# A change to a kernel

A Trainium2 kernel in Tile. Each change is traced through the code before it is run; then its result is given, and at the end why.

## The reference

~~~python
import jax, jax.numpy as jnp
from jax import lax
import numpy as np
D_MODEL = 1024
BATCH = 1
SEQ = 1024
DEPTH = 1
CHUNK = 64
EPS = 1e-6
N_BRANCH = 2
CONV_DIM = D_MODEL
CONV_WIDTH = 3
SSM_EXPAND = 2
D_SSM = SSM_EXPAND * D_MODEL
SSM_HEAD_DIM = 64
SSM_HEADS = D_SSM // SSM_HEAD_DIM
SSM_GROUPS = 8
SSM_STATE = 128
SSM_CONV_WIDTH = 4
SSM_CONV_DIM = D_SSM + 2 * SSM_GROUPS * SSM_STATE
DT_MIN = 1e-3
DT_MAX = 1e-1
D_FF = 4 * D_MODEL
N_MOD = 6
kernel_name = "hybrid_shortconv_ssd_gated_trunk"
def proj_sizes():
    return (N_BRANCH * D_MODEL,
            CONV_DIM, CONV_DIM, CONV_DIM,
            D_SSM,
            SSM_CONV_DIM,
            SSM_HEADS)
def rms_norm(x, w):
    xf = x.astype(jnp.float32)
    y = xf * lax.rsqrt(jnp.mean(xf * xf, axis=-1, keepdims=True) + EPS)
    return (y * w.astype(jnp.float32)).astype(x.dtype)
def causal_depthwise_conv(x, w):
    k = w.shape[0]
    return lax.conv_general_dilated(
        x, w[:, None, :].astype(x.dtype), window_strides=(1,), padding=((k - 1, 0),),
        dimension_numbers=('NWC', 'WIO', 'NWC'), feature_group_count=x.shape[-1])
def ssd_scan(x, a, b, c):
    bsz, seqlen, h, p = x.shape
    g, n = b.shape[-2:]
    r = h // g
    nc = seqlen // CHUNK
    def to_chunks(t):
        return jnp.moveaxis(t.reshape(bsz, nc, CHUNK, *t.shape[2:]), 1, 0)
    xs = (to_chunks(x.reshape(bsz, seqlen, g, r, p)),
          to_chunks(a.reshape(bsz, seqlen, g, r)),
          to_chunks(b), to_chunks(c))
    tril = jnp.tril(jnp.ones((CHUNK, CHUNK), dtype=bool))[None, :, :, None, None]
    def step(state, inp):
        xq, aq, bq, cq = inp
        a_cum = jnp.cumsum(aq, axis=1)
        seg = a_cum[:, :, None] - a_cum[:, None, :]
        decay = jnp.exp(jnp.where(tril, seg, -jnp.inf))
        scores = jnp.einsum('btgn,bsgn->btsg', cq, bq)
        y_diag = jnp.einsum('btsg,btsgr,bsgrp->btgrp', scores, decay, xq)
        y_off = jnp.einsum('btgn,bgrpn->btgrp', cq, state) * jnp.exp(a_cum)[..., None]
        to_end = jnp.exp(a_cum[:, -1:] - a_cum)
        new_state = (state * jnp.exp(a_cum[:, -1])[..., None, None]
                     + jnp.einsum('bsgn,bsgr,bsgrp->bgrpn', bq, to_end, xq))
        return new_state, y_diag + y_off
    state0 = jnp.zeros((bsz, g, r, p, n), jnp.float32)
    _, y = lax.scan(step, state0, xs)
    return jnp.moveaxis(y, 0, 1).reshape(bsz, seqlen, h, p)
def mixer_sublayer(u, w_in, conv_w, ssm_conv_w, ssm_conv_b, dt_bias, a_log, d_skip,
                   ssm_norm_w, w_conv_out, w_ssm_out, w_o):
    bsz, seqlen, _ = u.shape
    proj = u @ w_in
    split_at = [int(v) for v in np.cumsum(proj_sizes())[:-1]]
    gl, cb, cc, cx, z, xbc, dt = jnp.split(proj, split_at, axis=-1)
    y_conv = cb * causal_depthwise_conv(cc * cx, conv_w)
    p_conv = y_conv @ w_conv_out
    xbc = jax.nn.silu(causal_depthwise_conv(xbc, ssm_conv_w) + ssm_conv_b.astype(xbc.dtype))
    xbc = xbc.astype(jnp.float32)
    xs, bs, cs = jnp.split(xbc, [D_SSM, D_SSM + SSM_GROUPS * SSM_STATE], axis=-1)
    xs = xs.reshape(bsz, seqlen, SSM_HEADS, SSM_HEAD_DIM)
    bs = bs.reshape(bsz, seqlen, SSM_GROUPS, SSM_STATE)
    cs = cs.reshape(bsz, seqlen, SSM_GROUPS, SSM_STATE)
    dt = jax.nn.softplus(dt.astype(jnp.float32) + dt_bias.astype(jnp.float32))
    a = -jnp.exp(a_log.astype(jnp.float32))
    y = ssd_scan(xs * dt[..., None], dt * a, bs, cs)
    y = y + d_skip.astype(jnp.float32)[:, None] * xs
    y = y.reshape(bsz, seqlen, D_SSM) * jax.nn.silu(z.astype(jnp.float32))
    yg = y.reshape(bsz, seqlen, SSM_GROUPS, D_SSM // SSM_GROUPS)
    yg = yg * lax.rsqrt(jnp.mean(yg * yg, axis=-1, keepdims=True) + EPS)
    y = (yg.reshape(bsz, seqlen, D_SSM) * ssm_norm_w.astype(jnp.float32)).astype(u.dtype)
    p_ssm = y @ w_ssm_out
    g_conv, g_ssm = jnp.split(jax.nn.sigmoid(gl), 2, axis=-1)
    merged = g_conv * p_conv + g_ssm * p_ssm
    return merged @ w_o
def setup_inputs(seed: int = 0) -> dict:
    key = jax.random.key(seed)
    ks = jax.random.split(key, 24)
    d_proj = sum(proj_sizes())
    f32 = jnp.float32
    def nrm(k, shape, scale):
        return jax.random.normal(k, shape, f32) * scale
    dt0 = jnp.exp(jax.random.uniform(ks[10], (DEPTH, SSM_HEADS), f32,
                                     np.log(DT_MIN), np.log(DT_MAX)))
    dt_bias = dt0 + jnp.log(-jnp.expm1(-dt0))
    return {
        "x": nrm(ks[0], (BATCH, SEQ, D_MODEL), 1.0),
        "c": nrm(ks[1], (BATCH, D_MODEL), 1.0),
        "w_ada": nrm(ks[2], (DEPTH, D_MODEL, N_MOD * D_MODEL), 0.5 * D_MODEL ** -0.5),
        "b_ada": nrm(ks[3], (DEPTH, N_MOD * D_MODEL), 0.02),
        "ln1": 1.0 + nrm(ks[4], (DEPTH, D_MODEL), 0.1),
        "ln2": 1.0 + nrm(ks[5], (DEPTH, D_MODEL), 0.1),
        "w_in": nrm(ks[6], (DEPTH, D_MODEL, d_proj), D_MODEL ** -0.5),
        "conv_w": nrm(ks[7], (DEPTH, CONV_WIDTH, CONV_DIM), CONV_WIDTH ** -0.5),
        "ssm_conv_w": nrm(ks[8], (DEPTH, SSM_CONV_WIDTH, SSM_CONV_DIM), SSM_CONV_WIDTH ** -0.5),
        "ssm_conv_b": nrm(ks[9], (DEPTH, SSM_CONV_DIM), 0.01),
        "dt_bias": dt_bias,
        "a_log": jnp.log(jax.random.uniform(ks[11], (DEPTH, SSM_HEADS), f32, 1.0, 16.0)),
        "d_skip": 1.0 + nrm(ks[12], (DEPTH, SSM_HEADS), 0.1),
        "ssm_norm_w": 1.0 + nrm(ks[13], (DEPTH, D_SSM), 0.1),
        "w_conv_out": nrm(ks[14], (DEPTH, CONV_DIM, D_MODEL), CONV_DIM ** -0.5),
        "w_ssm_out": nrm(ks[15], (DEPTH, D_SSM, D_MODEL), D_SSM ** -0.5),
        "w_o": nrm(ks[16], (DEPTH, D_MODEL, D_MODEL), D_MODEL ** -0.5),
        "w_up": nrm(ks[17], (DEPTH, D_MODEL, D_FF), D_MODEL ** -0.5),
        "w_down": nrm(ks[18], (DEPTH, D_FF, D_MODEL), D_FF ** -0.5),
        "final_norm": 1.0 + nrm(ks[19], (D_MODEL,), 0.1),
    }
def reference(x, c, w_ada, b_ada, ln1, ln2, w_in, conv_w, ssm_conv_w, ssm_conv_b,
              dt_bias, a_log, d_skip, ssm_norm_w, w_conv_out, w_ssm_out, w_o,
              w_up, w_down, final_norm):
    bsz = x.shape[0]
    c_act = jax.nn.silu(c)
    for i in range(DEPTH):
        mod = (c_act @ w_ada[i] + b_ada[i]).reshape(bsz, N_MOD, D_MODEL)[:, :, None, :]
        shift1, scale1, gate1 = mod[:, 0], mod[:, 1], mod[:, 2]
        shift2, scale2, gate2 = mod[:, 3], mod[:, 4], mod[:, 5]
        u = rms_norm(x, ln1[i]) * (1.0 + scale1) + shift1
        mix = mixer_sublayer(u, w_in[i], conv_w[i], ssm_conv_w[i], ssm_conv_b[i], dt_bias[i],
                             a_log[i], d_skip[i], ssm_norm_w[i], w_conv_out[i],
                             w_ssm_out[i], w_o[i])
        x = x + gate1 * mix
        u2 = rms_norm(x, ln2[i]) * (1.0 + scale2) + shift2
        hid = jnp.square(jax.nn.relu(u2 @ w_up[i]))
        x = x + gate2 * (hid @ w_down[i])
    return rms_norm(x, final_norm)
_drawn_inputs = setup_inputs
def setup_inputs(seed=0):
    import zlib
    import numpy as np
    out = dict(_drawn_inputs(seed))
    spreads = {}
    factors = {'ssm_conv_b': 8.0, 'd_skip': 7.332, 'ssm_norm_w': 3.407}
    for name, (base, spread) in spreads.items():
        noise = np.random.default_rng([zlib.crc32(name.encode()), seed]).standard_normal(out[name].shape)
        drawn = base * np.exp(spread * noise) if base else spread * noise
        out[name] = __import__('jax').numpy.asarray(drawn.astype(out[name].dtype))
    for name, factor in factors.items():
        out[name] = (out[name] * factor).astype(out[name].dtype)
    return out
~~~

## The kernel

This version passes the check below. Parts that the changes do not touch are left out, as marked.

~~~python
import concourse.bass as bass
import concourse.tile as tile
from concourse import mybir
from concourse.masks import make_identity, make_upper_triangular
F32 = mybir.dt.float32
F32R = mybir.dt.float32r
I32 = mybir.dt.int32
AF = mybir.ActivationFunctionType
ALU = mybir.AluOpType
PSUM = bass.MemoryType.PSUM
DRAM = bass.MemoryType.DRAM
P = 128
T = 1024
H = 512
KT = 8
NH = 32
NG = 8
NC_ = 8
# ... lines 19 to 24 stand in the diff
SCW = CONVW + 24
SCB = SCW + 128
SNW = SCB + 32
BADA = SNW + 16
DSK = BADA + 48
NPAR = DSK + 16
def hybrid_trunk(tc, xT, par, hrows, crow, wada1, wada2, win, wdt, wco, wso, wo, wup, wdn, out):
    nc = tc.nc
    pe, act, dve, pool, sp = nc.tensor, nc.scalar, nc.vector, nc.gpsimd, nc.sync
    def tt(o, a, b, op, eng=dve):
        return eng.tensor_tensor(out=o, in0=a, in1=b, op=op)
    def stt(o, a, s, b, op0, op1):
        return dve.scalar_tensor_tensor(out=o, in0=a, scalar=s, in1=b, op0=op0, op1=op1)
    def tsc(o, a, s1, s2, op0, op1, eng=dve):
        return eng.tensor_scalar(out=o, in0=a, scalar1=s1, scalar2=s2, op0=op0, op1=op1)
    hs = [slice(0, H), slice(H, T)]
    cp = tc.alloc_tile_pool(name="const", bufs=1)
    wp = tc.alloc_tile_pool(name="weights", bufs=4)
    dp = tc.alloc_tile_pool(name="scratch", bufs=1, space=DRAM)
    cp2 = tc.alloc_tile_pool(name="const2", bufs=1, side="right")
    mm = tc.alloc_tile_pool(name="mm", bufs=4, space=PSUM)
    prm = cp.tile([P, NPAR], F32, name="prm")
    ident = cp.tile([P, P], F32, name="ident")
    tri = cp.tile([P, P], F32, name="tri")
    ones = cp.tile([P, P], F32, name="ones")
    onec = cp.tile([P, P], F32R, name="onec")
    mcol = cp.tile([P, 48], F32, name="mcol")
    s1c = cp.tile([P, 8], F32, name="s1c")
# ... lines 53 to 58 stand in the diff
    y_d = dp.tile([16, P, T], F32, name="y_d")
    ac_d = dp.tile([NH, T], F32, name="ac_d")
    ssq_d = dp.tile([NG, T], F32, name="ssq_d")
# ... lines 62 to 67 stand in the diff
        return raw
    def load_w(src, raw=None, eng=dve):
        if raw is None:
            raw = load_raw(src)
        hi = wp.tile([P, T], F32R, name="whi")
        act.copy(hi, raw)
        lo = wp.tile([P, T], F32R, name="wlo")
        tt(lo, raw, hi.bitcast(F32), ALU.subtract, eng=eng)
        return hi, lo
    def split(hi, lo, src):
        act.copy(hi, src)
        tt(lo, src, hi.bitcast(F32), ALU.subtract)
    def shift_split(hi, lo, src, col):
        act.activation(hi, src, AF.Identity, bias=col)
        stt(lo, src, col, hi.bitcast(F32), ALU.add, ALU.subtract)
    def mm3(outs, wh, wl, xh, xl, start, stop):
        for o, h_, l_ in zip(outs, xh, xl):
            pe.matmul(o, lhsT=wh, rhs=h_, start=start, stop=False)
            pe.matmul(o, lhsT=wh, rhs=l_, start=False, stop=False)
        for o, h_ in zip(outs, xh):
            pe.matmul(o, lhsT=wl, rhs=h_, start=False, stop=stop)
    def proj(w, xh, xl, nk=KT, base=0, halves=(0, 1), width=H):
        wh, wl = w
        ps = [mm.tile([P, H], F32, name="mm")[:, :width] for _ in halves]
        for k in range(nk):
            c0 = base + k * P
# ... lines 94 to 99 stand in the diff
        k1, k2 = hs
        def prod(o, w, i, x, first, last):
            for k in range(4):
                s_ = slice(i * H + k * P, i * H + k * P + P)
                for j, (l_, r_) in enumerate(((w[0], x[k][0]), (w[0], x[k][1]), (w[1], x[k][0]))):
                    pe.matmul(o, lhsT=l_[:, s_], rhs=r_, start=first and k == j == 0, stop=k == 3 and j == 2,
                              skip_group_check=True)
        def wsplit(src, n=T):
            hi = wp.tile([P, T], F32R, name="whi")[:, :n]
# ... lines 109 to 112 left out
        wa = wsplit(r0)
# ... lines 114 to 150 left out
        for _ in range(3):
# ... lines 152 to 155 left out
    class Stats:
        def __init__(self, tp, pp, eng, nsum, tag=0, width=H):
            self.tp, self.pp, self.eng, self.nsum, self.tag, self.w = tp, pp, eng, nsum, tag, width
            self.n = 0
        def cols(self, sq, first, last):
            if first:
                self.st = self.pp.tile([P, H], F32, name="st")
            for j in range(self.w // P):
                pe.matmul(self.st[:, j:j + 1], lhsT=sq[:, j * P:j * P + P], rhs=ones[:, 0:1],
                          start=first and j == 0, stop=last, skip_group_check=True)
        def add(self, src):
            n, self.n = self.n, self.n + 1
            acc = self.nsum and n == 0
            s_ = self.tp.tile([P, H], F32, name="sacc" if acc else f"ssq{self.tag}", bufs=2)[:, :self.w]
            act.activation(s_, src, AF.Square)
            if acc:
                self.acc = s_
            elif n < self.nsum:
                self.last_add = tt(self.acc, self.acc, s_, ALU.add, eng=self.eng)
                if n == self.nsum - 1:
                    self.cols(self.acc, True, n == 7)
            else:
                self.cols(s_, n == 0, n == 7)
            if n == 7:
                st = self.st
                nb = self.w // P
                r = rsqrt_eps(self.tp, st[:, 0:nb], 1.0 / T, [P, nb], "nst")
                dg = self.tp.tile([P, 4, P], F32, name="sdg", bufs=1)[:, 0:nb, :]
                self.dg = tt(dg, ident.unsqueeze(1).broadcast_to([P, nb, P]), r.unsqueeze(2).broadcast_to([P, nb, P]), ALU.mult)
                self.rb = self.pp.tile([P, H], F32, name="st")[:, :self.w]
                pe.matmul(self.rb, lhsT=ones, rhs=dg.rearrange("p j t -> p (j t)"), start=True, stop=True)
    up = tc.alloc_tile_pool(name="u", bufs=1, side="right")
    uh = [[up.tile([P, H], F32R, name=f"uh{k}{h}") for h in (0, 1)] for k in range(KT)]
    ul = [[up.tile([P, H], F32R, name=f"ul{k}{h}") for h in (0, 1)] for k in range(KT)]
    d0 = tc.alloc_tile_pool(name="dtc", bufs=1, side="right")
    dt_t = d0.tile([P, NC_, NH], F32, name="dt_t")
    de_t = d0.tile([P, NC_, NH], F32, name="de_t")
# ... lines 193 to 360 stand in the diff
    def xbc_tile(win_i, ci, dst):
        ps = proj(load_w(win[win_i]), uh, ul)
        raw = p2t.tile([P, T + 3], F32, name="raw")
        pool.memset(raw[:, 0:3], 0.0)
# ... lines 365 to 378 stand in the diff
        b = gtile(g)
        xbc_tile(b + 0, 2 * g, xs[:, 0, :])
# ... lines 381 to 393 stand in the diff
            acb = p2.tile([P, 4, P], F32, name="acb")
            sp.dma_start(acb, ac_d[4 * g:4 * g + 4, cs].partition_broadcast(P))
            A = psA.tile([P, 512], F32, name="A")
            pe.matmul(A[:, 0:P], lhsT=bf[:, cs], rhs=cf[:, cs], start=True, stop=True)
            pe.transpose(A[:, 128:256], xs[:, 0, cs], ident)
            pe.transpose(A[:, 256:384], xs[:, 1, cs], ident)
            pe.transpose(A[:, 384:512], bf[:, cs], ident)
            smk = p2.tile([P, P], F32, name="smk")
            tt(smk, A[:, 0:P], tri, ALU.mult)
            xd = p2.tile([P, 4, 64], F32, name="xd")
            xq = A[:, 128:384].rearrange("p (r k) -> p r k", r=4)
            tt(xd, xq, dt_t[:, c, 4 * g:4 * g + 4].unsqueeze(2).broadcast_to([P, 4, 64]), ALU.mult)
            if c < NC_ - 1:
                bt = p2.tile([P, P], F32, name="bt")
                act.copy(bt, A[:, 384:512])
                xe = p2.tile([P, 4, 64], F32, name="xe")
                tt(xe, xq, de_t[:, c, 4 * g:4 * g + 4].unsqueeze(2).broadcast_to([P, 4, 64]), ALU.mult)
# ... lines 411 to 418 stand in the diff
                o = 64 * (r % 2)
                pe.matmul(Bk[o:o + 64, P * (r // 2):P * (r // 2) + P], lhsT=xd[:, r, :], rhs=seg[:, r, :],
                          start=True, stop=True, skip_group_check=True)
            ydv = Bk[:, 0:256].rearrange("p (q t) -> p q t", q=2)
            if c > 0:
                for q in (0, 1):
                    pe.matmul(Bk[:, 256 + P * q:256 + P * q + P],
                              lhsT=state[:, 2 * q:2 * q + 2, :].rearrange("p r k -> p (r k)"),
                              rhs=cf[:, cs], start=True, stop=True, skip_group_check=True)
# ... lines 428 to 433 left out
                src = t1
            else:
                src = ydv
# ... lines 437 to 439 left out
            if c < NC_ - 1:
                C = psC.tile([P, H], F32, name="C")[:, 0:256]
                pe.matmul(C, lhsT=bt, rhs=xe.rearrange("p r k -> p (r k)"), start=True, stop=True)
                ns = p2.tile([P, 4, 64], F32, name="state")
                cv = C.rearrange("p (r k) -> p r k", r=4)
                if c == 0:
                    dve.tensor_copy(ns, cv)
                else:
# ... lines 448 to 461 stand in the diff
            pe.matmul(ps, lhsT=onec, rhs=sql, start=False, stop=True)
            act.copy(row, ps[0:1, :])
            act.dma_start(ssq_d[g:g + 1, hs[h]], row)
    cur = proj_group(0)
    for g in range(NG):
        ssd_group(g, *cur)
        if g < NG - 1:
            cur = proj_group(g + 1)
    for p_ in (psC, psB, psA, p2t, p2, p2g[1], p2g[0]):
# ... lines 471 to 479 stand in the diff
        for h in (0, 1):
            act.copy(ccs[:, hs[h]], cps[h])
# ... lines 482 to 498 stand in the diff
    tsc(r, r, 0.5, None, ALU.mult, ALU.bypass)
    act.dma_start(rst_d.rearrange("g (c t) -> (g c) t", t=P), r)
    p3.release()
    d0.release()
    up.release()
    sl = tc.alloc_tile_pool(name="slots", bufs=17, side="right", reuse_waits="tile")
    p4 = tc.alloc_tile_pool(name="p4", bufs=2, side="right", reuse_waits="tile")
    at = [[None, None] for _ in range(8)]
# ... lines 507 to 509 left out
        ps = proj(load_w(wco[f]), ych, ycl)
# ... lines 511 to 514 left out
    for p_ in reversed(ycp):
# ... lines 516 to 518 left out
    yp = [tc.alloc_tile_pool(name=f"yp{i}", bufs=1, reuse_waits="tile") for i in range(7)]
# ... lines 520 to 524 left out
                rb_ = p4.tile([P, T], F32, name="rb")
# ... lines 526 to 547 left out
    for p_ in reversed(yp):
        p_.release()
    p4.release()
    xp = tc.alloc_tile_pool(name="x1", bufs=1, reuse_waits="tile")
    p6 = tc.alloc_tile_pool(name="p6", bufs=2, reuse_waits="tile")
    tp = tc.alloc_tile_pool(name="tops", bufs=1, side="right", reuse_waits="tile")
    pst = tc.alloc_tile_pool(name="pst", bufs=2, space=PSUM)
    x1 = [[None, None] for _ in range(8)]
    u2 = [[None, None] for _ in range(8)]
    for h in (0, 1):
        st = Stats(p6, pst, pool, 7)
        for f in range(8):
            x_ = xp.tile([P, H], F32, name=f"x{f}{h}")
# ... lines 561 to 566 left out
        for k in range(8):
            x_ = x1[k][h]
            stt(x_, x_, s2c[:, k:k + 1], st.rb, ALU.mult, ALU.mult)
            u2[k][h] = [sl.tile([P, H], F32R, name=f"s{h}") for _ in (0, 1)]
            shift_split(*u2[k][h], x_, mcol[:, 24 + k:25 + k])
    u2h, u2l = [[[u2[k][h][i] for h in (0, 1)] for k in range(8)] for i in (0, 1)]
    ws = [load_w(wup[i]) for i in range(4)]
    for h in (0, 1):
        for i in range(4):
            ps, = proj(ws[i], u2h, u2l, halves=(h,))
            r = p6.tile([P, H], F32, name="hid0", bufs=3)
# ... lines 578 to 603 stand in the diff
            act.activation(r, src, AF.Relu)
            act.activation(r, r, AF.Square)
        strassen_pair(pe_, wup[f], wup[f + 1], X, up_evac)
        for i in (0, 1):
            pool.dma_start(hid_d[f + i], hid[i])
    pe_.release()
    tp.release()
    sl.release()
    xp = tc.alloc_tile_pool(name="x2", bufs=1, reuse_waits="tile")
    p7 = tc.alloc_tile_pool(name="p7", bufs=2, reuse_waits="tile")
    x1 = [[xp.tile([P, H], F32, name=f"y{f}{h}") for h in (0, 1)] for f in range(8)]
# ... lines 615 to 623 stand in the diff
        hl = [[t[:, 1, hs[0]], t[:, 1, hs[1]]] for t in hid]
        if b < 7:
            for f in range(8):
                if f % 2 == 0:
                    w = load_w(wdn[b, f // 2])
                if b == 0:
                    for h in (0, 1):
                        sp.dma_start(x1[f][h], x1_d[f, :, hs[h]])
# ... lines 632 to 634 left out
        else:
            ws = [load_w(wdn[b, i]) for i in range(4)]
            for t0, tw, onpool in PARTS:
                h, o = t0 // H, t0 % H
                win_ = slice(o, o + tw)
                st = Stats(p7, pst, pool, 6, width=tw)
                xs_ = [x1[f][h][:, win_] for f in range(8)]
                for f in range(8):
# ... lines 643 to 645 left out
                    st.add(xs_[f])
                    if f in onpool:
                        act.mul(xs_[f], xs_[f], prm[:, FNORM + f:FNORM + f + 1])
                rbs_ = p7.tile([P, H], F32, name="ut")[:, :tw]
                act.copy(rbs_, st.rb)
                for f in range(8):
                    if f in onpool:
                        tt(xs_[f], xs_[f], rbs_, ALU.mult, eng=pool)
# ... lines 654 to 660 stand in the diff
    import concourse.bacc as bacc
    from concourse.bass_utils import run_bass_kernel_spmd
    a = {k: np.asarray(v) for k, v in inputs.items()}
    D = 1024
    def cols(v):
        v = np.asarray(v)
        return v.reshape(-1, P).T
    def tiles(w, kt=KT):
# ... lines 669 to 675 left out
    wada = a["w_ada"][0]
    bada = a["b_ada"][0]
    w_in = a["w_in"][0]
    par = np.concatenate([
# ... lines 680 to 702 left out
        "win": tiles(np.concatenate(order, axis=1)),
# ... lines 704 to 719 left out
~~~

## The check

Each version is built for the chip and then run in the instruction-level simulator with its race detector on. The run must end, and the outputs must be finite and agree with the reference within bounds. A version can fail by a data race, a semaphore race, a deadlock, NaN or inf, wrong values, a read of memory that it has not written, or a refusal by the build. The simulator fills memory that was never written with NaN and refuses most reads of bytes that still belong to an earlier tile. Tile gives a tile its slot at its first write; tiles of one tag take their slots in the order in which the code first writes them, while other ready work may be reordered; a deadlock over slots is found when the kernel is built. The race detector takes semaphore waits and drains, with what follows from them, as order. Queue order serves between TensorE's matmuls and transposes, except in the row-tile case below; on another engine it does not order a compute instruction's write after an earlier compute instruction's read, whatever the distance. It also counts as data races, when nothing orders them, two engines on one PSUM bank and 32-partition quadrant, reads included; two matmuls from different row tiles of one tiling mode into one bank and quadrant; and two Pool instructions in which different Q7 cores both read or both write the same 16 partitions, the cores being counted from each operand's start partition. A wait on an engine's compute instruction covers its earlier compute instructions. Most reads of SBUF or PSUM bytes last written under another tensor's name are refused, padding included.

## Change 1, to the kernel above

~~~diff
--- before.py
+++ after.py
@@ -19,6 +19,7 @@
 EPS = 1e-6
 RSQRT_SEED = 0x5F3759DF
 WARM = 3
+NYE = 4
 PARTS = ((0, 512, (1, 4, 6)), (512, 256, (1, 3, 4, 6)), (768, 256, (2, 5)))
 LN1, LN2, FNORM = 0, 8, 16
 CONVW = 24
@@ -53,6 +54,7 @@
     s2c = cp.tile([P, 8], F32, name="s2c")
     g1c = cp.tile([P, 8], F32, name="g1c")
     cp.tile([P, 24], F32, name="lpad")
+    dcs = cp2.tile([P, 64], F32, name="dc")
     rp = tc.alloc_tile_pool(name="rpad", bufs=1, side="right")
     rp.tile([P, 24], F32, name="rpad")
     gl_d = dp.tile([16, P, T], F32, name="gl_d")
@@ -62,6 +64,8 @@
     rst_d = dp.tile([NG, T], F32, name="rst_d")
     x1_d = dp.tile([8, P, T], F32, name="x1_d")
     hid_d = dp.tile([32, P, T], F32, name="hid_d")
+    z_d = dp.tile([16, P, T], F32, name="z_d")
+    yc_d = dp.tile([NYE, P, T], F32, name="yc_d")
     def load_raw(src):
         raw = wp.tile([P, T], F32, name="wraw", bufs=3)
         sp.dma_start(raw, src)
@@ -94,6 +98,15 @@
             mm3(ps, wh[:, c0:c0 + P], wl[:, c0:c0 + P], [xh[k][h] for h in halves], [xl[k][h] for h in halves],
                 k == 0, k == nk - 1)
         return ps
+    def gtile(g):
+        return 40 + 6 * g
+    def tops_of(x4, c2, dc):
+        t11, t12, t21, t22 = x4
+        tt(t11, t12, t11, ALU.subtract)
+        stt(t12, t22, dc, t12, ALU.add, ALU.subtract)
+        stt(t22, t22, c2, t11, ALU.add, ALU.subtract)
+        stt(t21, t21, c2, t22, ALU.add, ALU.subtract)
+        return t11, t22, t12, t21
     def strassen_pair(tp_, w0, w1, X, evac):
         a, b, c, d = [mm.tile([P, H], F32, name="mm") for _ in range(4)]
         r0, r1 = load_raw(w0), load_raw(w1)
@@ -193,168 +206,242 @@
     acum = d0.tile([P, NC_, NH], F32, name="acum")
     edec = d0.tile([P, NC_, NH], F32, name="edec")
     hw = d0.tile([P, 128], F32, name="hw")
-    hb = d0.tile([P, 32], F32, name="hb")
-    with tc.tile_pool(name="p0", bufs=2) as p0, tc.tile_pool(name="p0x", bufs=1) as p0x, \
-            tc.tile_pool(name="ps0", bufs=2, space=PSUM) as ps0:
-        cb = p0x.tile([P, T], F32, name="cb")
-        ct = p0.tile([P, T], F32, name="ct", tag="glt")
-        dve.memset(ones, 1.0)
-        dve.tensor_copy(onec, ones)
-        make_identity(nc, ident)
-        make_upper_triangular(nc, tri, val=1.0, diag=True)
-        crw = p0.tile([1, T], F32, name="crw", tag="glt")
-        sp.dma_start(crw, crow)
-        sp.dma_start(prm, par)
+    hb = d0.tile([P, 64], F32, name="hb")[:, 0:32]
+    cbp = tc.alloc_tile_pool(name="cbp", bufs=1)
+    glp = tc.alloc_tile_pool(name="glp", bufs=2)
+    xk = {k: tc.alloc_tile_pool(name=f"xk{k}", bufs=1) for k in (3, 2, 1, 0)}
+    p0x = tc.alloc_tile_pool(name="p0x", bufs=1)
+    p0 = tc.alloc_tile_pool(name="p0", bufs=2)
+    ps0 = tc.alloc_tile_pool(name="ps0", bufs=2, space=PSUM)
+    cb = cbp.tile([P, T], F32, name="cb")
+    ct = glp.tile([P, T], F32, name="ct", tag="glt")
+    dve.memset(ones, 1.0)
+    dve.tensor_copy(onec, ones)
+    make_identity(nc, ident)
+    make_upper_triangular(nc, tri, val=1.0, diag=True)
+    crw = glp.tile([1, T], F32, name="crw", tag="glt")
+    sp.dma_start(crw, crow)
+    sp.dma_start(prm, par)
+    for h in (0, 1):
+        ps = mm.tile([P, H], F32, name="mm")
+        pe.matmul(ps, lhsT=ones[0:1, :], rhs=crw[:, hs[h]], start=True, stop=True)
+        act.activation(ct[:, hs[h]], ps, AF.Tanh, scale=0.5)
+        stt(cb[:, hs[h]], ct[:, hs[h]], 1.0, ps, ALU.add, ALU.mult)
+    xt = [[xk[k % 4].tile([P, H], F32, name=f"x{k}{h}") for h in (0, 1)] for k in range(KT)]
+    wa = {}
+    def load_ada(j):
+        for q in (1, 0):
+            wa[j, q] = p0.tile([P, T], F32, name="wada", bufs=4)
+            sp.dma_start(wa[j, q], wada1[j, :, q])
+    for h in (0, 1):
+        for k in range(KT):
+            sp.dma_start(xt[k][h], xT[k, :, hs[h]])
+    load_ada(0)
+    wps = mm.tile([P, H], F32, name="mm")
+    def gemv(w_, o, eng):
+        if eng is dve:
+            dve.tensor_tensor_reduce(out=w_, in0=w_, in1=cb, scale=0.5, scalar=prm[:, BADA + o:BADA + o + 1],
+                                     op0=ALU.mult, op1=ALU.add, accum_out=mcol[:, o:o + 1])
+        else:
+            tt(w_, w_, cb, ALU.mult, eng=pool)
+            ga = p0.tile([P, 1], F32, name="ga")
+            act.activation(w_, w_, AF.Copy, accum_out=ga)
+            stt(mcol[:, o:o + 1], ga, 0.5, prm[:, BADA + o:BADA + o + 1], ALU.mult, ALU.add)
+    rbs, sts = [], []
+    for h in (0, 1):
+        st = Stats(p0, ps0, pool if h else dve, 6 if h else 8, h)
+        for k in range(KT):
+            st.add(xt[k][h])
+        rb = p0x.tile([P, H], F32, name=f"rb{h}")
+        act.copy(rb, st.rb)
+        rbs.append(rb)
+        sts.append(st)
+        if h == 0:
+            for _ in range(WARM):
+                pe.matmul(wps, lhsT=ones, rhs=xt[0][0], start=True, stop=True)
+    ws = []
+    sps = [[None, None] for _ in range(4)]
+    for h in (0, 1):
+        for f in range(4):
+            pl, nm = (mm, "mm") if f < 2 else (ps0, ("sx", "st")[h])
+            sps[f][h] = pl.tile([P, H], F32, name=nm)
+    for j in range(KT):
+        if j:
+            load_ada(j)
+        if j in (0, 1):
+            for f in range(2):
+                ws.append(load_w(win[2 * j + f], eng=pool))
+        with tc.issue_after((sts[0].dg if j else sts[0].last_add).ins):
+            gemv(wa[j, 1], 8 + j, dve)
+        gemv(wa[j, 0], j, pool if j else dve)
+        stt(s1c[:, j:j + 1], mcol[:, 8 + j:9 + j], 1.0, prm[:, LN1 + j:LN1 + j + 1], ALU.add, ALU.mult)
         for h in (0, 1):
-            ps = mm.tile([P, H], F32, name="mm")
-            pe.matmul(ps, lhsT=ones[0:1, :], rhs=crw[:, hs[h]], start=True, stop=True)
-            act.activation(ct[:, hs[h]], ps, AF.Tanh, scale=0.5)
-            stt(cb[:, hs[h]], ct[:, hs[h]], 1.0, ps, ALU.add, ALU.mult)
-        xt = [[p0x.tile([P, H], F32, name=f"x{k}{h}") for h in (0, 1)] for k in range(KT)]
-        wa = {}
-        def load_ada(j):
-            for q in (1, 0):
-                wa[j, q] = p0.tile([P, T], F32, name="wada", bufs=4)
-                sp.dma_start(wa[j, q], wada1[j, :, q])
+            x_ = xt[j][h]
+            stt(x_, x_, s1c[:, j:j + 1], sts[0].rb if h == j == 0 else rbs[h], ALU.mult, ALU.mult)
+            shift_split(uh[j][h], ul[j][h], x_, mcol[:, j:j + 1])
+        if j == 0:
+            continue
+        for jj in ((0, 1) if j == 1 else (j,)):
+            for h in (0, 1):
+                for f in range(4):
+                    mm3([sps[f][h]], ws[f][0][:, jj * P:jj * P + P], ws[f][1][:, jj * P:jj * P + P],
+                        [uh[jj][h]], [ul[jj][h]], jj == 0, jj == KT - 1)
+    def gl_evac(f, ps):
+        t = glp.tile([P, T], F32, name="glt")
         for h in (0, 1):
-            for k in range(KT):
-                sp.dma_start(xt[k][h], xT[k, :, hs[h]])
-        load_ada(0)
-        wps = mm.tile([P, H], F32, name="mm")
-        def gemv(w_, o, eng):
-            if eng is dve:
-                dve.tensor_tensor_reduce(out=w_, in0=w_, in1=cb, scale=0.5, scalar=prm[:, BADA + o:BADA + o + 1],
-                                         op0=ALU.mult, op1=ALU.add, accum_out=mcol[:, o:o + 1])
-            else:
-                tt(w_, w_, cb, ALU.mult, eng=pool)
-                ga = p0.tile([P, 1], F32, name="ga")
-                act.activation(w_, w_, AF.Copy, accum_out=ga)
-                stt(mcol[:, o:o + 1], ga, 0.5, prm[:, BADA + o:BADA + o + 1], ALU.mult, ALU.add)
-        rbs, sts = [], []
-        for h in (0, 1):
-            st = Stats(p0, ps0, pool if h else dve, 6 if h else 8, h)
-            for k in range(KT):
-                st.add(xt[k][h])
-            rb = p0x.tile([P, H], F32, name=f"rb{h}")
-            act.copy(rb, st.rb)
-            rbs.append(rb)
-            sts.append(st)
-            if h == 0:
-                for _ in range(WARM):
-                    pe.matmul(wps, lhsT=ones, rhs=xt[0][0], start=True, stop=True)
-        ws = []
-        sps = [[None, None] for _ in range(4)]
-        for h in (0, 1):
-            for f in range(4):
-                pl, nm = (mm, "mm") if f < 2 else (ps0, ("sx", "st")[h])
-                sps[f][h] = pl.tile([P, H], F32, name=nm)
-        for j in range(KT):
-            if j:
-                load_ada(j)
-            if j in (0, 1):
-                for f in range(2):
-                    ws.append(load_w(win[2 * j + f], eng=pool))
-            with tc.issue_after((sts[0].dg if j else sts[0].last_add).ins):
-                gemv(wa[j, 1], 8 + j, dve)
-            gemv(wa[j, 0], j, pool if j else dve)
-            stt(s1c[:, j:j + 1], mcol[:, 8 + j:9 + j], 1.0, prm[:, LN1 + j:LN1 + j + 1], ALU.add, ALU.mult)
-            for h in (0, 1):
-                x_ = xt[j][h]
-                stt(x_, x_, s1c[:, j:j + 1], sts[0].rb if h == j == 0 else rbs[h], ALU.mult, ALU.mult)
-                shift_split(uh[j][h], ul[j][h], x_, mcol[:, j:j + 1])
-            if j == 0:
-                continue
-            for jj in ((0, 1) if j == 1 else (j,)):
-                for h in (0, 1):
-                    for f in range(4):
-                        mm3([sps[f][h]], ws[f][0][:, jj * P:jj * P + P], ws[f][1][:, jj * P:jj * P + P],
-                            [uh[jj][h]], [ul[jj][h]], jj == 0, jj == KT - 1)
-        def gl_evac(f, ps):
-            t = p0.tile([P, T], F32, name="glt")
-            for h in (0, 1):
-                act.activation(t[:, hs[h]], ps[h], AF.Tanh, scale=0.5)
-            act.dma_start(gl_d[f], t)
-        for f in range(4):
-            gl_evac(f, sps[f])
-        dtb = p0x.tile([P, NH], F32, name="dtb")
-        sp.dma_start(dtb, hrows[0].partition_broadcast(P))
-        alg = p0x.tile([P, NH], F32, name="alg")
-        sp.dma_start(alg, hrows[1].partition_broadcast(P))
-        wdr = p0x.tile([P, KT, NH], F32, name="wdr")
-        sp.dma_start(wdr, wdt)
-        wd = p0x.tile([P, KT, 2 * NH], F32R, name="wd")
-        act.copy(wd[:, :, 0:NH], wdr)
-        tt(wd[:, :, NH:2 * NH], wdr, wd[:, :, 0:NH].bitcast(F32), ALU.subtract)
-        dtT = p0x.tile([2 * NH, T], F32, name="dtT", tag="dact")
-        for h in (0, 1):
-            ps = ps0.tile([P, H], F32, name="st")
-            for k in range(KT):
-                pe.matmul(ps[:2 * NH], lhsT=wd[:, k, :], rhs=uh[k][h], start=k == 0, stop=False)
-                pe.matmul(ps[:2 * NH], lhsT=wd[:, k, :], rhs=ul[k][h], start=False, stop=k == KT - 1)
-            act.copy(dtT[:, hs[h]], ps[:2 * NH])
-        sel = p0x.tile([2 * NH, NH], F32, name="sel")
-        tt(sel, ident[:2 * NH, 0:NH], ident[:2 * NH, NH:2 * NH], ALU.add)
+            act.activation(t[:, hs[h]], ps[h], AF.Tanh, scale=0.5)
+        act.dma_start(gl_d[f], t)
+    for f in range(4):
+        gl_evac(f, sps[f])
+    p0.release()
+    p0x.release()
+    ws = [load_w(win[f]) for f in (4, 5)]
+    tks, X = [], {n: [] for n in ("11", "21", "22", "T1", "T2", "T3", "T4")}
+    dc1 = dcs[:, 8:12]
+    tt(dc1, mcol[:, 4:8], mcol[:, 0:4], ALU.subtract)
+    for k in range(4):
+        tks.append(tc.alloc_tile_pool(name=f"tk{k}", bufs=1, side="right", reuse_waits="tile"))
+        for i, t in zip((0, 1, 2, 3), tops_of(xt[k] + xt[k + 4], mcol[:, 4 + k:5 + k], dc1[:, k:k + 1])):
+            o = [tks[-1].tile([P, H], F32R, name=f"t{i}{j}") for j in (0, 1)]
+            split(*o, t)
+            X[f"T{i + 1}"].append(o)
+        X["11"].append([uh[k][0], ul[k][0]])
+        X["21"].append([uh[k + 4][0], ul[k + 4][0]])
+        X["22"].append([uh[k + 4][1], ul[k + 4][1]])
+        xk[k].release()
+    for f in (4, 5):
+        gl_evac(f, proj(ws[f - 4], uh, ul))
+    p0d = tc.alloc_tile_pool(name="p0d", bufs=1, reuse_waits="tile")
+    dtb = p0d.tile([P, NH], F32, name="dtb")
+    sp.dma_start(dtb, hrows[0].partition_broadcast(P))
+    alg = p0d.tile([P, NH], F32, name="alg")
+    sp.dma_start(alg, hrows[1].partition_broadcast(P))
+    wdr = p0d.tile([P, KT, NH], F32, name="wdr")
+    sp.dma_start(wdr, wdt)
+    wd = p0d.tile([P, KT, 2 * NH], F32R, name="wd")
+    act.copy(wd[:, :, 0:NH], wdr)
+    tt(wd[:, :, NH:2 * NH], wdr, wd[:, :, 0:NH].bitcast(F32), ALU.subtract)
+    dtT = p0d.tile([2 * NH, T], F32, name="dtT", tag="dact")
+    for h in (0, 1):
         ps = ps0.tile([P, H], F32, name="st")
-        for c in range(NC_):
-            pe.matmul(ps[:, c * NH:c * NH + NH], lhsT=dtT[:, c * P:c * P + P], rhs=sel, start=True, stop=True)
-        C2 = NC_ * NH
-        def sm(name):
-            return p0x.tile([P, C2], F32, name=name)
-        def as3(a):
-            return a.rearrange("p (c h) -> p c h", c=NC_)
-        v = sm("v")
-        tt(as3(v), as3(ps[:, :C2]), dtb.unsqueeze(1).broadcast_to([P, NC_, NH]), ALU.add)
-        ev = sm("ev")
-        act.activation(ev, v, AF.Abs)
-        act.activation(ev, ev, AF.Exp, scale=-1.0)
-        den = sm("den")
-        tsc(den, ev, 2.0, None, ALU.add, ALU.bypass)
-        dve.reciprocal(den, den)
-        tt(ev, ev, den, ALU.mult)
-        z2 = sm("z2")
-        tt(z2, ev, ev, ALU.mult)
-        tsc(den, z2, 2.0 / 19.0, 2.0 / 17.0, ALU.mult, ALU.add)
-        for n in (15, 13, 11, 9, 7, 5, 3, 1):
-            tt(den, den, z2, ALU.mult)
-            tsc(den, den, 2.0 / n, None, ALU.add, ALU.bypass)
-        tt(den, den, ev, ALU.mult)
-        dtf = dt_t.rearrange("p c h -> p (c h)")
-        stt(dtf, v, 0.0, den, ALU.max, ALU.add)
-        act.activation(alg, alg, AF.Exp)
-        stt(as3(z2), dt_t, -1.0, alg.unsqueeze(1).broadcast_to([P, NC_, NH]), ALU.mult, ALU.mult)
-        strict = p0x.tile([P, P], F32, name="strict")
-        tsc(strict, tri, -1.0, 1.0, ALU.mult, ALU.add)
+        for k in range(KT):
+            pe.matmul(ps[:2 * NH], lhsT=wd[:, k, :], rhs=uh[k][h], start=k == 0, stop=False)
+            pe.matmul(ps[:2 * NH], lhsT=wd[:, k, :], rhs=ul[k][h], start=False, stop=k == KT - 1)
+        act.copy(dtT[:, hs[h]], ps[:2 * NH])
+    sel = p0d.tile([2 * NH, NH], F32, name="sel")
+    tt(sel, ident[:2 * NH, 0:NH], ident[:2 * NH, NH:2 * NH], ALU.add)
+    ps = ps0.tile([P, H], F32, name="st")
+    for c in range(NC_):
+        pe.matmul(ps[:, c * NH:c * NH + NH], lhsT=dtT[:, c * P:c * P + P], rhs=sel, start=True, stop=True)
+    C2 = NC_ * NH
+    def sm(name):
+        return p0d.tile([P, C2], F32, name=name)
+    def as3(a):
+        return a.rearrange("p (c h) -> p c h", c=NC_)
+    v = sm("v")
+    tt(as3(v), as3(ps[:, :C2]), dtb.unsqueeze(1).broadcast_to([P, NC_, NH]), ALU.add)
+    ev = sm("ev")
+    act.activation(ev, v, AF.Abs)
+    act.activation(ev, ev, AF.Exp, scale=-1.0)
+    den = sm("den")
+    tsc(den, ev, 2.0, None, ALU.add, ALU.bypass)
+    dve.reciprocal(den, den)
+    tt(ev, ev, den, ALU.mult)
+    z2 = sm("z2")
+    tt(z2, ev, ev, ALU.mult)
+    tsc(den, z2, 2.0 / 19.0, 2.0 / 17.0, ALU.mult, ALU.add)
+    for n in (15, 13, 11, 9, 7, 5, 3, 1):
+        tt(den, den, z2, ALU.mult)
+        tsc(den, den, 2.0 / n, None, ALU.add, ALU.bypass)
+    tt(den, den, ev, ALU.mult)
+    dtf = dt_t.rearrange("p c h -> p (c h)")
+    stt(dtf, v, 0.0, den, ALU.max, ALU.add)
+    act.activation(alg, alg, AF.Exp)
+    stt(as3(z2), dt_t, -1.0, alg.unsqueeze(1).broadcast_to([P, NC_, NH]), ALU.mult, ALU.mult)
+    strict = p0d.tile([P, P], F32, name="strict")
+    tsc(strict, tri, -1.0, 1.0, ALU.mult, ALU.add)
+    ps = ps0.tile([P, H], F32, name="st")
+    pe.matmul(ps[:, :C2], lhsT=tri, rhs=z2, start=True, stop=True)
+    act.copy(acum.rearrange("p c h -> p (c h)"), ps[:, :C2])
+    ps = ps0.tile([P, H], F32, name="st")
+    pe.matmul(ps[:, :C2], lhsT=strict, rhs=z2, start=True, stop=True)
+    pe.matmul(ps[:, C2:2 * C2], lhsT=ones, rhs=z2, start=True, stop=True)
+    act.activation(v, ps[:, :C2], AF.Exp)
+    act.activation(edec.rearrange("p c h -> p (c h)"), ps[:, C2:2 * C2], AF.Exp)
+    tt(de_t.rearrange("p c h -> p (c h)"), dtf, v, ALU.mult)
+    acT = p0d.tile([NH, T], F32, name="acT", tag="dact")
+    for h in (0, 1):
         ps = ps0.tile([P, H], F32, name="st")
-        pe.matmul(ps[:, :C2], lhsT=tri, rhs=z2, start=True, stop=True)
-        act.copy(acum.rearrange("p c h -> p (c h)"), ps[:, :C2])
-        ps = ps0.tile([P, H], F32, name="st")
-        pe.matmul(ps[:, :C2], lhsT=strict, rhs=z2, start=True, stop=True)
-        pe.matmul(ps[:, C2:2 * C2], lhsT=ones, rhs=z2, start=True, stop=True)
-        act.activation(v, ps[:, :C2], AF.Exp)
-        act.activation(edec.rearrange("p c h -> p (c h)"), ps[:, C2:2 * C2], AF.Exp)
-        tt(de_t.rearrange("p c h -> p (c h)"), dtf, v, ALU.mult)
-        acT = p0x.tile([NH, T], F32, name="acT", tag="dact")
-        for h in (0, 1):
-            ps = ps0.tile([P, H], F32, name="st")
-            for c in range(4):
-                pe.transpose(ps[:NH, c * P:c * P + P], acum[:, 4 * h + c, :], ident)
-            act.copy(acT[:, hs[h]], ps[:NH])
-        act.dma_start(ac_d, acT)
-        tsc(hw, prm[:, SCW:SCW + 128], 0.5, None, ALU.mult, ALU.bypass)
-        tsc(hb, prm[:, SCB:SCB + 32], 0.5, None, ALU.mult, ALU.bypass)
-        for f in range(4, 16):
-            gl_evac(f, proj(load_w(win[f]), uh, ul))
-            for i in range(3 * (f - 4), min(3 * (f - 4) + 3, 32)):
-                w_ = p0.tile([P, T], F32, name="wada", bufs=4)
-                sp.dma_start(w_, wada2[i])
-                gemv(w_, 16 + i, dve)
-        stt(s2c, mcol[:, 32:40], 1.0, prm[:, LN2:LN2 + 8], ALU.add, ALU.mult)
-        tsc(g1c, mcol[:, 16:24], 0.5, None, ALU.mult, ALU.bypass)
-    def gtile(g):
-        return 40 + 6 * g
-    p2g = [tc.alloc_tile_pool(name=f"p2g{i}", bufs=1) for i in (0, 1)]
-    p2 = tc.alloc_tile_pool(name="p2", bufs=2)
-    p2t = tc.alloc_tile_pool(name="p2t", bufs=2)
+        for c in range(4):
+            pe.transpose(ps[:NH, c * P:c * P + P], acum[:, 4 * h + c, :], ident)
+        act.copy(acT[:, hs[h]], ps[:NH])
+    act.dma_start(ac_d, acT)
+    tsc(hw, prm[:, SCW:SCW + 128], 0.5, None, ALU.mult, ALU.bypass)
+    tsc(hb, prm[:, SCB:SCB + 32], 0.5, None, ALU.mult, ALU.bypass)
+    p0d.release()
+    ps0.release()
+    pe1 = tc.alloc_tile_pool(name="pe1", bufs=2, reuse_waits="tile")
+    gem = iter(range(32))
+    def gemvs(n):
+        for _, i in zip(range(n), gem):
+            w_ = pe1.tile([P, T + 32], F32, name="wv", bufs=1)[:, 0:T]
+            pool.dma_start(w_, wada2[i])
+            gemv(w_, 16 + i, dve)
+    for f in range(6, 16, 2):
+        ts_ = [glp.tile([P, T], F32, name="glt") for _ in (0, 1)]
+        def gl_ev(i, h, src):
+            act.activation(ts_[i][:, hs[h]], src, AF.Tanh, scale=0.5)
+        gemvs(3)
+        strassen_pair(pe1, win[f], win[f + 1], X, gl_ev)
+        for i in (0, 1):
+            act.dma_start(gl_d[f + i], ts_[i])
+    for g in range(NG):
+        ts_ = [glp.tile([P, T], F32, name="glt") for _ in (0, 1)]
+        def z_ev(i, h, src):
+            t = ts_[i][:, hs[h]]
+            act.activation(t, src, AF.Tanh, scale=0.5)
+            stt(t, t, 1.0, src, ALU.add, ALU.mult)
+        gemvs(3)
+        strassen_pair(pe1, win[gtile(g) + 4], win[gtile(g) + 5], X, z_ev)
+        for i in (0, 1):
+            act.dma_start(z_d[2 * g + i], ts_[i])
+    stt(s2c, mcol[:, 32:40], 1.0, prm[:, LN2:LN2 + 8], ALU.add, ALU.mult)
+    tsc(g1c, mcol[:, 16:24], 0.5, None, ALU.mult, ALU.bypass)
+    def taps(o, v, f):
+        w0 = CONVW + 3 * f
+        act.mul(o, v[:, 2:2 + T], prm[:, w0 + 2:w0 + 3])
+        for j in (1, 0):
+            stt(o, v[:, j:j + T], prm[:, w0 + j:w0 + j + 1], o, ALU.mult, ALU.add)
+    for f0 in range(0, NYE, 2):
+        ys_ = []
+        for f in (f0, f0 + 1):
+            y = glp.tile([P, T], F32, name="glt")
+            v = pe1.tile([P, T + 32], F32, name="wv", bufs=1)
+            pool.memset(v[:, 0:2], 0.0)
+            keep = {}
+            def v_ev(i, h, src):
+                if (i, h) == (1, 1):
+                    keep[0] = src
+                elif (i, h) == (0, 0):
+                    act.copy(y[:, hs[0]], src)
+                else:
+                    tt(v[:, 2 + H * h:2 + H * h + H], src, keep[0] if h else y[:, hs[0]], ALU.mult)
+            strassen_pair(pe1, win[17 + 3 * f], win[16 + 3 * f], X, v_ev)
+            taps(y, v, f)
+            ys_.append(y)
+        def y_ev(i, h, src):
+            tt(ys_[i][:, hs[h]], src, ys_[i][:, hs[h]], ALU.mult)
+        strassen_pair(pe1, win[18 + 3 * f0], win[21 + 3 * f0], X, y_ev)
+        for i in (0, 1):
+            act.dma_start(yc_d[f0 + i], ys_[i])
+    pe1.release()
+    for p_ in reversed(tks):
+        p_.release()
+    glp.release()
+    cbp.release()
+    p2g = [tc.alloc_tile_pool(name=f"p2g{i}", bufs=1, reuse_waits="tile") for i in (0, 1)]
+    p2 = tc.alloc_tile_pool(name="p2", bufs=2, reuse_waits="tile")
+    p2t = tc.alloc_tile_pool(name="p2t", bufs=2, reuse_waits="tile")
     psA = tc.alloc_tile_pool(name="psA", bufs=2, space=PSUM)
     psB = tc.alloc_tile_pool(name="psB", bufs=1, space=PSUM)
     psC = tc.alloc_tile_pool(name="psC", bufs=1, space=PSUM)
@@ -365,14 +452,14 @@
         for h in (0, 1):
             act.copy(raw[:, 3 + H * h:3 + H * h + H], ps[h])
         a = p2t.tile([P, T], F32, name="cacc")
-        tsc(a, raw[:, 3:3 + T], hw[:, 4 * ci + 3:4 * ci + 4], hb[:, ci:ci + 1], ALU.mult, ALU.add)
+        for h in (0, 1):
+            act.activation(a[:, hs[h]], ps[h], AF.Identity, bias=hb[:, ci:ci + 1], scale=hw[:, 4 * ci + 3:4 * ci + 4])
         for j in (2, 1, 0):
             stt(a, raw[:, j:j + T], hw[:, 4 * ci + j:4 * ci + j + 1], a, ALU.mult, ALU.add)
         act.activation(dst, a, AF.Tanh)
         stt(dst, dst, 1.0, a, ALU.add, ALU.mult)
     def proj_group(g):
         pg = p2g[g % 2]
-        zs = pg.tile([P, 2, T], F32, name="zs")
         xs = pg.tile([P, 2, T], F32, name="xs")
         bf = pg.tile([P, T], F32, name="bf")
         cf = pg.tile([P, T], F32, name="cf")
@@ -381,13 +468,8 @@
         xbc_tile(b + 1, 2 * g + 1, xs[:, 1, :])
         xbc_tile(b + 2, 16 + g, bf)
         xbc_tile(b + 3, 24 + g, cf)
-        for q in (0, 1):
-            ps = proj(load_w(win[b + 4 + q]), uh, ul)
-            for h in (0, 1):
-                act.activation(zs[:, q, hs[h]], ps[h], AF.Tanh, scale=0.5)
-                stt(zs[:, q, hs[h]], zs[:, q, hs[h]], 1.0, ps[h], ALU.add, ALU.mult)
-        return xs, bf, cf, zs
-    def ssd_group(g, xs, bf, cf, zs):
+        return xs, bf, cf
+    def ssd_group(g, xs, bf, cf):
         state = None
         for c in range(NC_):
             cs = slice(c * P, c * P + P)
@@ -411,8 +493,8 @@
             seg = p2.tile([P, 4, P], F32, name="seg")
             for r in range(4):
                 hd = 4 * g + r
-                tsc(seg[:, r, :], acb[:, r, :], acum[:, c, hd:hd + 1], 0.0, ALU.subtract, ALU.min)
-            act.activation(seg, seg, AF.Exp)
+                act.activation(seg[:, r, :], acb[:, r, :], AF.Relu, bias=acum[:, c, hd:hd + 1], scale=-1.0)
+            act.activation(seg, seg, AF.Exp, scale=-1.0)
             tt(seg, seg, smk.unsqueeze(1).broadcast_to([P, 4, P]), ALU.mult)
             Bk = psB.tile([P, 512], F32, name="B")
             for r in range(4):
@@ -448,14 +530,16 @@
                     tt(ns, state, edec[:, c, 4 * g:4 * g + 4].unsqueeze(2).broadcast_to([P, 4, 64]), ALU.mult)
                     tt(ns, cv, ns, ALU.add)
                 state = ns
+        zs = [p2.tile([P, T], F32, name="zs") for _ in (0, 1)]
         for q in (0, 1):
-            tt(xs[:, q, :], xs[:, q, :], zs[:, q, :], ALU.mult, eng=pool)
+            sp.dma_start(zs[q], z_d[2 * g + q])
+            tt(xs[:, q, :], xs[:, q, :], zs[q], ALU.mult, eng=pool)
             pool.dma_start(y_d[2 * g + q], xs[:, q, :])
-            act.activation(zs[:, q, :], xs[:, q, :], AF.Square)
-        tt(zs[:, 0, :], zs[:, 0, :], zs[:, 1, :], ALU.add, eng=pool)
+            act.activation(zs[q], xs[:, q, :], AF.Square)
+        tt(zs[0], zs[0], zs[1], ALU.add, eng=pool)
         for h in (0, 1):
             sqh, sql = [p2.tile([P, H], F32R, name=n, tag="seg") for n in ("sqh", "sql")]
-            split(sqh, sql, zs[:, 0, hs[h]])
+            split(sqh, sql, zs[0][:, hs[h]])
             row = p2.tile([1, H], F32, name="row", bufs=1)
             ps = psC.tile([P, H], F32, name="C")
             pe.matmul(ps, lhsT=onec, rhs=sqh, start=True, stop=False)
@@ -471,9 +555,15 @@
         p_.release()
     ycp = [tc.alloc_tile_pool(name=f"yc{f}", bufs=1, reuse_waits="tile") for f in range(8)]
     p3 = tc.alloc_tile_pool(name="p3", bufs=2, side="right", reuse_waits="tile")
-    ych, ycl = [], []
-    for f in range(8):
+    yc = {}
+    for f in [*range(NYE, 8), *range(NYE)]:
         ccs = p3.tile([P, T], F32, name="ccs")
+        yc[f] = [[ycp[f].tile([P, H], F32R, name=f"yc{f}{h}{i}") for i in (0, 1)] for h in (0, 1)]
+        if f < NYE:
+            sp.dma_start(ccs, yc_d[f])
+            for h in (0, 1):
+                split(*yc[f][h], ccs[:, hs[h]])
+            continue
         v = p3.tile([P, T + 2], F32, name="vv")
         pool.memset(v[:, 0:2], 0.0)
         cps = proj(load_w(win[16 + 3 * f]), uh, ul)
@@ -482,17 +572,12 @@
         xps = proj(load_w(win[17 + 3 * f]), uh, ul)
         for h in (0, 1):
             tt(v[:, 2 + H * h:2 + H * h + H], xps[h], ccs[:, hs[h]], ALU.mult)
-        w0 = CONVW + 3 * f
-        tsc(ccs, v[:, 2:2 + T], prm[:, w0 + 2:w0 + 3], None, ALU.mult, ALU.bypass)
-        for j in (1, 0):
-            stt(ccs, v[:, j:j + T], prm[:, w0 + j:w0 + j + 1], ccs, ALU.mult, ALU.add)
+        taps(ccs, v, f)
         bps = proj(load_w(win[18 + 3 * f]), uh, ul)
-        yc = [[ycp[f].tile([P, H], F32R, name=f"yc{f}{h}{i}") for i in (0, 1)] for h in (0, 1)]
         for h in (0, 1):
             tt(ccs[:, hs[h]], bps[h], ccs[:, hs[h]], ALU.mult)
-            split(yc[h][0], yc[h][1], ccs[:, hs[h]])
-        ych.append([yc[0][0], yc[1][0]])
-        ycl.append([yc[0][1], yc[1][1]])
+            split(*yc[f][h], ccs[:, hs[h]])
+    ych, ycl = [[[yc[f][h][i] for h in (0, 1)] for f in range(8)] for i in (0, 1)]
     sq = p3.tile([64, P], F32, name="sq", bufs=1)
     sp.dma_start(sq, ssq_d.rearrange("g (c t) -> (g c) t", t=P))
     r = rsqrt_eps(p3, sq, 1.0 / 1024.0, [64, P], "y")
@@ -578,26 +663,27 @@
             act.activation(r, ps, AF.Relu)
             act.activation(r, r, AF.Square)
             pool.dma_start(hid_d[i, :, hs[h]], r)
-    tops = [[], [], [], []]
-    dc = cp2.tile([P, 64], F32, name="dc")[:, 0:4]
-    tt(dc, mcol[:, 28:32], mcol[:, 24:28], ALU.subtract)
+    X = {n: [] for n in ("11", "21", "22", "T1", "T2", "T3", "T4")}
+    tt(dcs[:, 0:4], mcol[:, 28:32], mcol[:, 24:28], ALU.subtract)
     for k in range(4):
-        t11, t12, t21, t22 = x1[k] + x1[k + 4]
-        c2 = mcol[:, 28 + k:29 + k]
-        tt(t11, t12, t11, ALU.subtract)
-        stt(t12, t22, dc[:, k:k + 1], t12, ALU.add, ALU.subtract)
-        stt(t22, t22, c2, t11, ALU.add, ALU.subtract)
-        stt(t21, t21, c2, t22, ALU.add, ALU.subtract)
-        for i, t in enumerate((t11, t22, t12, t21)):
+        for i, t in enumerate(tops_of(x1[k] + x1[k + 4], mcol[:, 28 + k:29 + k], dcs[:, k:k + 1])):
             o = [(sl.tile([P, H], F32R, name="s1") if i == 3 else tp.tile([P, H], F32R, name=f"t{i}{k}{j}")) for j in (0, 1)]
             split(*o, t)
-            tops[i].append(o)
-    X = {"11": [u2[k][0] for k in range(4)], "21": [u2[k][0] for k in range(4, 8)],
-         "22": [u2[k][1] for k in range(4, 8)], "T1": tops[0], "T2": tops[1], "T3": tops[2], "T4": tops[3]}
+            X[f"T{i + 1}"].append(o)
+        X["11"].append(u2[k][0])
+        X["21"].append(u2[k + 4][0])
+        X["22"].append(u2[k + 4][1])
     p6.release()
     xp.release()
+    ph = tc.alloc_tile_pool(name="hids", bufs=2, reuse_waits="tile")
     pe_ = tc.alloc_tile_pool(name="up", bufs=2, reuse_waits="tile")
+    def load_hid(i):
+        hr = ph.tile([P, T], F32, name="hr")
+        pool.dma_start(hr, hid_d[i])
+        return hr
     for f in range(4, 32, 2):
+        if f == 30:
+            hrs = [load_hid(i) for i in range(2)]
         hid = [pe_.tile([P, T], F32, name="hid", bufs=3) for _ in (0, 1)]
         def up_evac(i, h, src):
             r = hid[i][:, hs[h]]
@@ -615,9 +701,11 @@
     for b in range(8):
         hid = []
         for i in range(4):
-            hr = p7.tile([P, T], F32, name="hr", bufs=3)
-            pool.dma_start(hr, hid_d[4 * b + i])
-            t = p7.tile([P, 2, T], F32R, name="hid", bufs=8)
+            hr = hrs.pop(0) if hrs else load_hid(4 * b + i)
+            if i < 2 and b % 2 == 0:
+                t = ph.tile([P, 2, T], F32R, name="hida")
+            else:
+                t = p7.tile([P, 2, T], F32R, name="hid", bufs=6)
             split(t[:, 0, :], t[:, 1, :], hr)
             hid.append(t)
         hh = [[t[:, 0, hs[0]], t[:, 0, hs[1]]] for t in hid]
@@ -654,7 +742,7 @@
                     else:
                         stt(xs_[f], xs_[f], prm[:, FNORM + f:FNORM + f + 1], st.rb, ALU.mult, ALU.mult)
                     (sp if f % 2 else act).dma_start(out[f, :, t0:t0 + tw], xs_[f])
-    for p_ in (pst, p7, xp, rp, cp2, mm, dp, wp, cp):
+    for p_ in (pst, p7, xp, ph, rp, cp2, mm, dp, wp, cp):
         p_.release()
 def kernel(**inputs):
     import numpy as np
~~~

### Trace

1. Hunks in order.
- Header: constant `NYE = 4`.
- Consts: tile `dcs` in `cp2`, name "dc", [P, 64].
- DRAM: `z_d` (16 tiles) and `yc_d` (4 tiles).
- Helpers: `gtile` moved up, `tops_of` added.
- Prologue: `hb` padded; p0 and p0x split into `cbp`, `glp`, `xk3..xk0`, `p0x`, `p0`, `ps0`; right pools `tk0..3` hold the T tiles; `p0d` takes the dt work; `pe1` serves Strassen for gl 6..15, z, and conv tiles 0..3; `gemvs` runs the 32 wada2 products.
- `xbc_tile`: first tap on ACT, straight from PSUM.
- Groups: `zs` leaves p2g and is loaded from `z_d` into p2; `seg` is made on ACT.
- Conv: order 4..7, 0..3, with a load from `yc_d`.
- Up and down: `tops_of`, pool `ph`, tags hr (2), hida (2), hid (6).
- End: `ph` joins the release list.

2. Pool stack. Left order after weights is cbp, glp, xk3, xk2, xk1, xk0, p0x, p0. Releases are p0, p0x, then `xk[k].release()` for k = 0, 1, 2, 3, each on top. `xt[k]` lives in `xk[k % 4]`, so xk0 holds x0 and x4, both last read by the trip k = 0. Next come p0d, released, then pe1, released, glp, cbp. Right: u, dtc, tk0..3, removed in reverse before p3. At the end p7, xp, ph matches allocation ph, x2, p7. The stack order closes.

3. PSUM. mm takes 4 banks and ps0 takes st ×2 and sx ×2: 8. ps0 is released before psA 2, psB 1, psC 1: 8 again. During gl and z Strassen only mm's four tiles are used by the printed line `a, b, c, d`. Closed.

4. SBUF in the prologue. Constants: 1152 (prm, NPAR = 288) + 2048 + 192 + 96 + 96 = 3584 B. Weights: 11 × 4096 = 45056. Right: 256 + 96 + 65536 + 4096 + 512 + 256 = 70752. Sum 119392 B. The usable figure in the Trainium skill (SBUF) is about 208 KiB = 212992, leaving 93600. With cb 4096, glt 8192, xk 32768, p0x 4096 and p0 about 30 KiB, about 79 KiB is used. At tk3: 4096 + 8192 + 8192 (xk3) + 65536 = 86016, which fits in 93600. p0d has 93600 − 77824 = 15776: dtb, alg, sel 384, wdr 1024, wd 2048, dact 4096, v/ev/den/z2 4096, strict 512 = 12160, fits.

5. pe1 has the same 15776 by that figure: wv is 4224, leaving 11552 by it for Strassen's own temporaries, whose lines are left out. In the up phase: 3584 + 45056 + 352 + sl 69632 + tp 49152 + ph 24576 + hid 12288 = 204640, leaving 8352 by that figure for the same temporaries. Both totals depend on hidden tiles. This stays a residual risk, and the up phase is the tighter one.

6. Algebra of `tops_of`. The `xt` tiles hold u without its shift, since `shift_split` adds `mcol[:, j]`. t11 = x12 − x11 has equal shifts on both sides. t12 = x22 + (s[k+4] − s[k]) − x12 = u22 − u12. t22 = x22 + s[k+4] − t11 = u22 − T1. t21 = x21 + s[k+4] − t22 = u21 − T2. With `mcol[:, 4 + k]` and `dc1 = mcol[4:8] − mcol[0:4]` these are right. The returned order t11, t22, t12, t21 equals the old enumeration. X pairs are [hi, lo], as `prod` reads them. `dcs` columns 8..11 and later 0..3 are each written before they are read.

7. Does the early rewrite of `xt` hurt a reader? `uh` and `ul` come from it through `shift_split`, emitted earlier, and Tile orders the write after. rb and `st.rb` are not read after the j loop. Closed.

8. `gemvs(3)`: `zip(range(n), gem)` draws the range first, so no index is lost when the range ends. Five gl trips give 15 and the z trips supply the other 17: i = 0..31 all done, then s2c and g1c read mcol 16..23 and 32..39. cb is released only after conv. wv is one slot, filled by DMA, reduced on DVE, then refilled. Closed.

9. gl: f = 0..3 from sps, 4 and 5 by proj, 6..15 in pairs: all 16 written. z: `win[gtile(g) + 4]` and `+ 5` go to `z_d[2g]`, `z_d[2g + 1]`, with the same formula as the removed block. `ssd_group` loads those two. Who orders the load after the store? `z_d` is one DRAM tile under one name and Tile tracks it. zs has 2 slots, both taken per group; their last readers (the splits) belong to the same group, so the next group can get them.

10. glt slots (2). Each pair takes two and frees them by the output DMA. In conv, y of f0 takes one, y of f0+1 the other; `y_ev` and the DMAs end them; trip f0 = 2 then waits on those DMAs only. No cycle.

11. Conv through Strassen. w0 = `win[17 + 3f]` (cx), w1 = `win[16 + 3f]` (cc). Evac (0,0) copies cx half 0 to y; (1,0) multiplies cc by it. Evac (1,1) keeps cc half 1; (0,1) multiplies cx by it. This needs (0,0) before (1,0), and (1,1) before (0,1). It also needs the kept src to stay unmodified, and at most one of the two srcs to be PSUM: the Trainium skill (PSUM) says that VectorE reads a second PSUM input as zeros. The evac calls and src memories are in lines left out. A wrong order for half 1 would raise KeyError on `keep[0]`. Printed lines neither confirm nor break it.

12. The rest of conv: v columns 0..1 are zeroed, 2..1025 written, and taps read j..j+1023 with j ≤ 2, inside written columns. `act.mul` overwrites y only after v has consumed its half 0. `y_ev` pairs 18 + 3f0 and 21 + 3f0, the cb tiles of f0 and f0+1. `yc_d` 0..3 are all written, then read and split. `ych` and `ycl` index [f][h] as before.

13. `xbc_tile`: scale and bias are both [P, 1] pointers, legal for ACTIVATE; value hw·ps + hb is unchanged. PSUM is read by ACT only. `seg`: Relu(acum − acb), then Exp with scale −1, equals exp(min(acb − acum, 0)). Identical, no overflow.

14. Down phase. At f = 30 `load_hid(0)` and `(1)` fill both hr slots; `hid_d[0..3]` come from the early loop, so they are written. The pops serve b = 0, i = 0, 1; i = 2 takes the slot freed by the split of i = 0. hida serves i < 2 of even b. hid needs 2 for b = 0 and 4 for b = 1, six in all; b = 2 takes slots whose matmuls in b = 0 are earlier. b = 7 takes 4. No slot cycle.

15. Weights: `ws` for 4 and 5 waits for two of the four starting pairs, whose matmuls are all emitted earlier. No split of a T tile is needed by them. No deadlock.

16. Weighing. No printed line fails. The riskiest new access is `tt(v…, src, keep[0] …)`; its legality hangs on the hidden evac order and memory, followed by the two space sums of step 5. For the printed accesses, the riskiest is the `z_d` load, closed by its single DRAM tile name. The forecast is a pass, with those residual risks.

Verdict before the run: it passes the check (chance of passing: 77 in 100).

### Result

The version passed the check. It also gave the right result on a Trainium2 chip.

## Why change 1 passed

A near version produced NaN or inf:

~~~text
NonfiniteError: dt.float32@acb_3953_set+256:[[512, 128], [1, 128]]_acted has 3695 nonfinite elements, 22.552490234375%
~~~

From that version to this one:

~~~diff
--- before.py
+++ after.py
@@ -204,5 +204,5 @@
     dt_t = d0.tile([P, NC_, NH], F32, name="dt_t")
     de_t = d0.tile([P, NC_, NH], F32, name="de_t")
-    nac = d0.tile([P, NC_, NH], F32, name="nac")
+    acum = d0.tile([P, NC_, NH], F32, name="acum")
     edec = d0.tile([P, NC_, NH], F32, name="edec")
     hw = d0.tile([P, 128], F32, name="hw")
@@ -363,7 +363,5 @@
     ps = ps0.tile([P, H], F32, name="st")
     pe.matmul(ps[:, :C2], lhsT=tri, rhs=z2, start=True, stop=True)
-    acum = p0d.tile([P, NC_, NH], F32, name="acum")
     act.copy(acum.rearrange("p c h -> p (c h)"), ps[:, :C2])
-    act.mul(nac.rearrange("p c h -> p (c h)"), ps[:, :C2], -1.0)
     ps = ps0.tile([P, H], F32, name="st")
     pe.matmul(ps[:, :C2], lhsT=strict, rhs=z2, start=True, stop=True)
@@ -496,6 +494,7 @@
             for r in range(4):
                 hd = 4 * g + r
-                act.activation(seg[:, r, :], acb[:, r, :], AF.Exp, bias=nac[:, c, hd:hd + 1])
-            stt(seg, seg, 1.0, smk.unsqueeze(1).broadcast_to([P, 4, P]), ALU.min, ALU.mult)
+                act.activation(seg[:, r, :], acb[:, r, :], AF.Relu, bias=acum[:, c, hd:hd + 1], scale=-1.0)
+            act.activation(seg, seg, AF.Exp, scale=-1.0)
+            tt(seg, seg, smk.unsqueeze(1).broadcast_to([P, 4, P]), ALU.mult)
             Bk = psB.tile([P, 512], F32, name="B")
             for r in range(4):
~~~

In `seg`, partition s and column t need exp(acb − acum), and only t ≥ s survives `tri`. For t < s the difference is positive, the sum of up to 127 decay steps, and can pass fp32's exp range. The passing version takes `AF.Relu` with `bias=acum[:, c, hd:hd + 1], scale=-1.0`, so the value is at least 0. `AF.Exp, scale=-1.0` then gives at most 1 for every entry, before `smk` zeroes the masked ones.

The near version ran `AF.Exp, bias=nac[...]` first and applied `ALU.min` with 1.0 afterwards, in the next instruction. The message names an activation result on `acb` at offset 256, which is r = 2, over 128 × 128 values. 3695 of 16384 is 22.55%, below the 8128 masked entries with t < s; that all lie there is likely, not shown.

The deciding rule is the check's: NaN or inf on the way fails, even where a later clamp would hide it. The clamp of +inf to 1 and a mask of 0 would likely leave the output right on a chip (not run). The move of `acum` from `p0d` to `d0` only keeps the un-negated sum alive for the new bias.

The trace in hindsight. The forecast was right. Step 13 decided it: exp(min(acb − acum, 0)) cannot overflow. It gave this one line and the closing step ranked other accesses as riskier. Step 9 is false in a detail: "their last readers (the splits)" holds for `zs[0]` only; `zs[1]` is last read by the Pool add `tt(zs[0], zs[0], zs[1], ...)`. The byte sums recount as written: 119392, 86016, 12160 and 204640. Steps 5 and 11 rested on left-out Strassen lines. The pass settles both doubts: the temporaries fit, and the evac order and operand memories suit `keep`.

To carry over. When a masked exponential is rewritten, check that its argument is clamped before the Exp for the entries that the mask discards, because this check refuses an inf even if a later min and a zero mask would remove it.
